# A change to a kernel

A Trainium2 kernel in Tile. Each change is traced through the code before it is run; then its result is given, and at the end why.

## The inputs

From the reference program:

~~~python
D_MODEL = 1024
BATCH = 1
SEQ = 256
DEPTH = 1
MOBA_HEADS = 8
MOBA_HEAD_DIM = 64
MOBA_BLOCK = 256
MOBA_TOPK = 3
MOBA_Q_CHUNK = 16
MOBA_WIDTH = MOBA_HEADS * MOBA_HEAD_DIM
DIFF_HEADS = 4
DIFF_HEAD_DIM = 64
DIFF_Q_BLOCK = 128
DIFF_WIDTH = DIFF_HEADS * 2 * DIFF_HEAD_DIM
N_BRANCHES = 2
IN_COLS = 3 * MOBA_WIDTH + 3 * DIFF_WIDTH + N_BRANCHES * D_MODEL
D_FF = -(-8 * D_MODEL // (3 * 256)) * 256
NORM_EPS = 1e-6
SUBLN_EPS = 1e-5
ALIBI_MAX_BIAS = 8.0
NEG = -1e30
kernel_name = 'hybrid_moba_diffattn_gated_sandwich_block'
_drawn_inputs = setup_inputs
def setup_inputs(seed: int = 0) -> dict:
    key = jax.random.key(seed)
    ks = jax.random.split(key, 17)
    L, D = DEPTH, D_MODEL
    def normal(k, shape, scale):
        return jax.random.normal(k, shape, dtype=jnp.float32) * scale
    def gain(k, n):
        return 1.0 + normal(k, (L, n), 0.05)
    return {
        'x': normal(ks[0], (BATCH, SEQ, D), 1.0),
        'norm_mix_pre_g': gain(ks[1], D),
        'w_in': normal(ks[2], (L, D, IN_COLS), D ** -0.5),
        'w_branch_a': normal(ks[3], (L, MOBA_WIDTH, D), MOBA_WIDTH ** -0.5),
        'w_branch_b': normal(ks[4], (L, DIFF_WIDTH, D), DIFF_WIDTH ** -0.5),
        'lam_q1': normal(ks[5], (L, DIFF_HEAD_DIM), 0.1),
        'lam_k1': normal(ks[6], (L, DIFF_HEAD_DIM), 0.1),
        'lam_q2': normal(ks[7], (L, DIFF_HEAD_DIM), 0.1),
        'lam_k2': normal(ks[8], (L, DIFF_HEAD_DIM), 0.1),
        'diff_subln_g': gain(ks[9], 2 * DIFF_HEAD_DIM),
        'w_out': normal(ks[10], (L, D, D), D ** -0.5),
        'norm_mix_post_g': gain(ks[11], D),
        'norm_ffn_pre_g': gain(ks[12], D),
        'w_gate': normal(ks[13], (L, D, D_FF), D ** -0.5),
        'w_up': normal(ks[14], (L, D, D_FF), D ** -0.5),
        'w_down': normal(ks[15], (L, D_FF, D), D_FF ** -0.5),
        'norm_ffn_post_g': gain(ks[16], D),
    }
def setup_inputs(seed=0):
    import zlib
    import numpy as np
    out = dict(_drawn_inputs(seed))
    spreads = {}
    factors = {}
    for name, (base, spread) in spreads.items():
        noise = np.random.default_rng([zlib.crc32(name.encode()), seed]).standard_normal(out[name].shape)
        drawn = base * np.exp(spread * noise) if base else spread * noise
        out[name] = __import__('jax').numpy.asarray(drawn.astype(out[name].dtype))
    for name, factor in factors.items():
        out[name] = (out[name] * factor).astype(out[name].dtype)
    return out
~~~

## The kernel

This version passes the check below. Parts that the changes do not touch are left out, as marked.

~~~python
import math
from contextlib import ExitStack
import numpy as np
import concourse.bass as bass
import concourse.tile as tile
from concourse import mybir
from concourse.masks import make_identity
from concourse._compat import with_exitstack
import concourse._compat as _compat
def _quiet(msg, *args, **kwargs):
    pass
_compat.warn_once_per_call_stack = _quiet
_compat.log.warn_once_per_call_stack = _quiet
F32 = mybir.dt.float32
F32R = mybir.dt.float32r
BF16 = mybir.dt.bfloat16
AF = mybir.ActivationFunctionType
OP = mybir.AluOpType
AX = mybir.AxisListType
P = 128
D = 1024
S = 256
NT = S // P
KT = D // P
HD = 64
NPAIR = 8
DFF = 2816
NFF = DFF // P
NORM_EPS = 1e-6
SUBLN_EPS = 1e-5
LAM_INIT = 0.8 - 0.6 * math.exp(-0.3 * 0)
MASK = -1e30
GROUPS = [2, 0, 1, 5, 3, 4, 6, 7, 8, 9]
AHEAD = 4
MAN = 14
RAMP = [1,1,1,1,1,1,1,2,2,2,2,2,3,3,4,4]
NST = 2
SMW = 12
MOBA = [25,31,36,42]
DIFF = [48,54,60,66]
RBW = 4
WB = 5
RB = 7
NWARM = 13
NAT = 4
UNITS = [("R", 4), ("W", 6), ("R", 10), ("W", 12), ("R", 16), ("W", 18)]
def _slopes():
    n = 12
    sl = [float(np.float32(2.0 ** (-8.0 * i / n))) for i in range(1, n + 1)]
    diff = [2, 5, 8, 11]
    moba = [i for i in range(n) if i not in diff]
    return [sl[i] for i in moba] + [sl[i] for i in diff]
@with_exitstack
def tile_hybrid_block(
# ... lines 55 to 68 left out
    norm_ffn_pre_g: bass.AP,
    w_gate: bass.AP,
    w_up: bass.AP,
    w_down: bass.AP,
    norm_ffn_post_g: bass.AP,
    out: bass.AP,
):
    nc = tc.nc
    PSUM = bass.MemoryType.PSUM
    ctx.enter_context(tc.manual_schedule(engines={mybir.EngineType.PE, mybir.EngineType.SP}))
    const = ctx.enter_context(tc.tile_pool(name="const", bufs=1))
    wpool = ctx.enter_context(tc.tile_pool(name="wpool", bufs=WB))
    work = ctx.enter_context(tc.tile_pool(name="work", bufs=2))
    psum = ctx.enter_context(tc.tile_pool(name="psum", bufs=1, space=PSUM))
    def page(i, name, dt=F32):
        return const.tile([P, 1024], dt, tag=f"g{i}", name=name)
    turn = []
    def ps(tag):
        if tag == "s":
            turn.append(tag)
            tag = "s" + "ab"[len(turn) % 2]
        return psum.tile([P, 512], F32, tag=tag, bufs={"acc": 4}.get(tag, 1), name=tag)
    gran, jobs, job_of, extra, place = {}, [], {}, [], {}
    raw_order, page_order, raw_home, free = [], [], [], []
    cur = dict(raw=0, page=0, job=0, extra=0)
    there = []
    def raw_of(views, a, home="raw", name=None, behind=None):
        return dict(views=views, a=a, uses=0, home=home, there=False, pair=(), more=(), name=name, behind=behind)
    def rows(w, r0, nr, c0, ncol):
        return w[0, r0:r0 + nr * P, c0:c0 + ncol].rearrange("(a p) c -> p a c", p=P)
    def raw1(w, r0, nr, c0, ncol):
        return raw_of([(slice(0, ncol), rows(w, r0, nr, c0, ncol))], nr)
    def touch(r):
        if not r["there"]:
            r["there"] = True
            (page_order if r["home"] == "page" else raw_order).append(r)
    def use(*rs):
        for r in rs:
            touch(r)
            r["uses"] += 1
    def release(*rs):
        for r in rs:
            r["uses"] -= 1
            if not r["uses"] and r["home"] == "page":
                free.append(r["page"])
        load_raws()
    def add_job(fn, keys=()):
        jobs.append(fn)
        for k in keys:
            job_of[k] = len(jobs)
    def load_raw(r):
        if r["home"] == "page":
            r["page"] = free.pop(0)
            t = page(r["page"], "wpage")
        else:
            t = wpool.tile([P, 1024], F32, tag="raw", name="wraw", bufs=RB)
            raw_home.append(r)
        r["flat"] = t
        r["tile"] = t.rearrange("p (a c) -> p a c", a=r["a"])
        cur[r["home"]] += 1
        there.append(r["name"])
    def load_raws():
        while cur["raw"] < len(raw_order) and (len(raw_home) < RB or not raw_home[-RB]["uses"]):
            load(raw_order[cur["raw"]])
        while cur["page"] < len(page_order) and free and page_order[cur["page"]]["behind"] in (None, *there):
            load(page_order[cur["page"]])
    def load(r):
        load_raw(r)
        for c, v in r["views"]:
            nc.sync.dma_start(r["tile"][:, :, c], v)
        for n in range(max(len(q["more"]) for q in r["pair"]) if r["pair"] else 0):
            for q in r["pair"]:
                nc.gpsimd.dma_start(q["tile"], q["more"][n], accum_op=OP.add)
    def granule(n):
        g = gran[n]
        if g["hi"] is None:
            if n in place:
                g["hi"], g["lo"] = place[n]()
            else:
                g["hi"] = wpool.tile([P, 1024], F32R, tag="hi", name="whi")
                g["lo"] = wpool.tile([P, 1024], F32R, tag="lo", name="wlo")
        return g
    HALF = [slice(0, 512), slice(512, 1024)]
    def split_part(n, c, copy=None):
        g = granule(n)
        src, hi, lo = [t[:, c] for t in (g["raw"]["flat"], g["hi"], g["lo"])]
        if copy is None:
            nc.scalar.activation(hi, src, AF.Copy)
        else:
            copy(hi, src)
        nc.vector.tensor_tensor(lo, src, hi.bitcast(F32), op=OP.subtract)
        release(g["raw"])
    def new_gran(n, r):
        gran[n] = dict(raw=r, a=r["a"], hi=None, lo=None)
    def job_split(n, r, halves=None):
        if n not in gran:
            new_gran(n, r)
        if halves is None:
            use(r)
            add_job(lambda: split_part(n, slice(0, 1024)), [(n, 0), (n, 1)])
        for h in halves or ():
            use(r)
            add_job(lambda h=h: split_part(n, HALF[h]), [(n, h)])
    def split_to(n):
        while cur["job"] < min(n, len(jobs)):
            cur["job"] += 1
            jobs[cur["job"] - 1]()
    def W(n):
        g = gran[n]
        return [t.rearrange("p (a c) -> p a c", a=g["a"]) for t in (g["hi"], g["lo"])]
    def mm3(dst, l, r, start, stop, **kw):
        (lh, ll), (rh, rl) = l, r
        nc.tensor.matmul(dst, lh, rh, start=start, stop=False, **kw)
        nc.tensor.matmul(dst, lh, rl, start=False, stop=False, **kw)
        nc.tensor.matmul(dst, ll, rh, start=False, stop=stop, **kw)
    def split(src, hi, lo, scale=None):
        if scale is None:
            nc.scalar.activation(hi, src, AF.Copy)
            nc.vector.tensor_tensor(lo, src, hi.bitcast(F32), op=OP.subtract)
        else:
            nc.scalar.activation(hi, src, AF.Copy, scale=scale)
            nc.vector.scalar_tensor_tensor(lo, src, scale, hi.bitcast(F32), op0=OP.mult, op1=OP.subtract)
    for g in GROUPS:
        for kc in range(4):
            job_split(("p", g, kc), raw1(w_in, kc * 2 * P, 2, g * 512, 512), (0, 1))
    mix_order = [("ab", 0), ("ab", 1), ("ab", 2), ("z", 0), ("ab", 3), ("z", 1), ("ab", 4), ("z", 2), ("ab", 5),
                 ("ab", 6), ("ab", 7), ("z", 3)]
    zr = [raw1(w_out, k * P, 1, 0, 1024) for k in range(KT)]
    for n, i in mix_order:
        if n == "z":
            job_split((n, i), zr[i])
        elif i % 2 == 0:
            for s, w in enumerate((w_branch_a, w_branch_b)):
                job_split((n, i // 2, s), raw1(w, 0, 4, i * P, 256))
    for h in range(2):
        for k in range(4, KT):
            job_split(("z", k), zr[k], (h,))
    nr = {(nm, kc): raw1(w, kc * 2 * P, 2, 0, NAT * P) for nm, w in (("gn", w_gate), ("un", w_up)) for kc in range(4)}
    for kc in range(2):
        new_gran(("gn", kc), nr["gn", kc])
        for j in range(2):
            use(nr["gn", kc])
            extra.append((("gn", kc), HALF[j]))
    for kc in range(2, 4):
        job_split(("gn", kc), nr["gn", kc], (0, 1))
    job_split(("un", 0), nr["un", 0], (0, 1))
    NTAIL = 4
    dr = [raw1(w_down, f * P, 1, 0, 1024) for f in range(NFF)]
    for f in range(NFF):
        dr[f]["name"] = ("d", f)
    wsum, sjobs = {}, []
    def job_add(dst, a, b):
        use(a, b)
        touch(dst)
        def f():
            nc.vector.tensor_tensor(dst["flat"], a["flat"], b["flat"], op=OP.add)
            release(a, b)
        add_job(f)
    def job_more(r):
        add_job(lambda: nc.gpsimd.dma_start(r["tile"], r["then"], accum_op=OP.add))
    def raws_of_W(f):
        def v(w, k0, i):
            return rows(w, (k0 + 2 * i) * P, 2, f * P, 512)
        def two(*wk, behind=None):
            p = [raw_of([(slice(0, 512), v(*wk[0], i))], 2, "page", behind=behind) for i in range(2)]
            for i in range(2):
                p[i]["more"] = [v(*x, i) for x in wk[1:]]
            p[1]["pair"] = p if wk[1:] else ()
            return p
        first = f == UNITS[1][1]
        b = {"11": two((w_gate, 0), behind=("d", 0) if first else None),
             "T1": two((w_gate, 0), (w_up, 0), behind=("d", 1) if first else None),
             "T3": two((w_up, 0), (w_up, 4), behind=("d", 1) if first else None),
             "22": two((w_up, 4), behind=("d", 3) if first else None), "21": two((w_gate, 4))}
        b["T2"] = b["T4"] = b["11"]
        for i in range(2):
            b["11"][i]["then"] = v(w_gate, 4, i)
        return b
    def units_before(i):
        k, f0 = UNITS[i]
        if i == 0:
            return list(range(NAT))
        kb, fb = UNITS[i - 1]
        return list(range(fb, fb + (4 if kb == "W" else 2)))
    sjobs = [raw_of([], 2, "page") for i in range(4)]
    def s_jobs(*ns):
        def f():
            if ns[0] == 0:
                use(*sjobs)
            for n in ns:
                add_job(lambda n=n: s_step(n))
        return [f]
    def plan_W(i):
        zs = [("z", f) for f in units_before(i)]
        if len(zs) == 2:
            return ["11", "T1", "T2", zs[0], "22", "T3"] + \
                (["21", zs[1], "T4"] if i < len(UNITS) - 1 else ["21", "T4", zs[1]])
        return ["11", "T1", "T2", zs[0], "22", zs[1], "T3", zs[2], "21"] + \
            ([zs[3], "T4"] if i < len(UNITS) - 1 else ["T4", zs[3]])
    for ui, (kind, f0) in enumerate(UNITS):
        if kind == "R":
            rr = [raw_of([(slice(0, 256), rows(w_gate, 2 * kc * P, 2, f0 * P, 256)),
                          (slice(256, 512), rows(w_up, 2 * kc * P, 2, f0 * P, 256))], 2) for kc in range(4)]
            todo = [lambda kc=kc: job_split(("r", f0, kc), rr[kc]) for kc in range(4)]
            if ui == 0:
                uns = [lambda kc=kc: job_split(("un", kc), nr["un", kc]) for kc in range(1, 4)]
                todo = uns[0:1] + s_jobs(0) + uns[1:2] + s_jobs(1) + uns[2:3] + s_jobs(2, 3, 4, 5) + todo[0:2] + \
                    s_jobs(6) + todo[2:3] + s_jobs(7, 8) + todo[3:4]
            todo += [lambda i=i: job_split(("d", i), dr[i]) for i in units_before(ui)]
        else:
            b, todo = raws_of_W(f0), []
            for n in ("11", "T1", "T3", "22", "21"):
                for r in b[n]:
                    touch(r)
            for n in plan_W(ui):
                if n[0] == "z":
                    todo.append(lambda f=n[1]: job_split(("d", f), dr[f]))
                    continue
                for i in range(2):
                    if n == "T1":
                        todo.append(lambda i=i: job_split(("T1", f0, i), b["T1"][i]))
                        todo.append(lambda i=i: job_add(b["T2"][i], b["11"][i], b["T3"][i]))
                    else:
                        todo.append(lambda n=n, i=i: job_split((n, f0, i), b[n][i]))
                    if n == "T2":
                        todo.append(lambda i=i: job_more(b["T2"][i]))
        for f in todo:
            f()
    for f in range(NFF - NTAIL, NFF):
        job_split(("d", f), dr[f])
    active = []
    def run(slots, ahead, starts={}):
        need = [max([job_of[h] for h in s["need"] if h in job_of], default=0) for s in slots]
        for i, s in enumerate(slots):
            split_to(max(need[:i + 1 + ahead(i)], default=0))
            for th in starts.get(i, []):
                active.append(th)
            s["pe"]()
            for f in s.get("post", []):
                f()
            for th in list(active) if not s.get("short") else ():
                try:
                    next(th)
                except StopIteration:
                    active.remove(th)
    def granules_ahead(slots, n, most, late):
        def f(i):
            j, seen = i + 1, set()
            while j < len(slots) and j - i <= most:
                seen |= {x for x, _ in slots[j]["need"]} - {x for x, _ in slots[i]["need"]}
                if len(seen) > n - (i >= len(slots) - late):
                    break
                j += 1
            return j - i - 1
        return f
    E = mybir.EngineType
    order = tc.manual_schedule(engines={E.Activation, E.DVE, E.Pool})
    order.__enter__()
    grow = const.tile([17, P], F32, tag="grow", name="grow")
    warm = const.tile([P, 2 * P], BF16, tag="warm", name="warm")
    nc.vector.memset(warm, 0.0)
    first = work.tile([P, 1], F32, tag="zs", name="first")
    nc.vector.memset(first, 0.0)
    nc.scalar.activation(first, first, AF.Copy)
    xt = const.tile([P, NT, D], F32, tag="xt", name="xt")
    def load_x(k0, n):
        cs = slice(k0 * P, (k0 + n) * P)
        nc.sync.dma_start(xt[:, :, cs], x[0, :, cs].rearrange("(t p) c -> p t c", p=P))
    def load_raw_parts(i):
        r = raw_order[i]
        load_raw(r)
        v = r["views"][0][1]
        return [lambda a=a: nc.sync.dma_start(r["tile"][:, a, :], v[:, a, :]) for a in range(r["a"])]
    nc.sync.dma_start(grow[0:8, :], norm_mix_pre_g.rearrange("o (k p) -> (o k) p", p=P))
    load_x(0, 1)
    parts = load_raw_parts(0)
    parts[0]()
    load_x(1, 1)
    parts[1]()
    load_x(2, 2)
    for f in load_raw_parts(1):
        f()
    load_x(4, 2)
    for f in load_raw_parts(2):
        f()
    load_x(6, 2)
    load_raws()
    ident = const.tile([P, P], F32, tag="ident", name="ident")
    make_identity(nc, ident)
    mhalf = const.tile([P, 1], F32, tag="mhalf", name="mhalf")
    nc.gpsimd.memset(mhalf, -0.5)
    ones = const.tile([P, P], F32, tag="ones", name="ones")
    nc.gpsimd.memset(ones, 1.0)
    def keep_warm(n, b=None):
        b = ps("t") if b is None else b
        for _ in range(n):
            nc.tensor.matmul(b[:, 0:2 * P], warm[:, 0:P], warm, start=True, stop=True)
    wb = ps("pv")
    keep_warm(NWARM, wb)
    gT = const.tile([P, 17], F32, tag="gT", name="gT")
    def gains(a, b):
        pg = ps("t")
        nc.tensor.transpose(pg[:, 0:b - a], grow[a:b, :], ident[a:b, a:b])
        nc.vector.tensor_copy(gT[:, a:b], pg[:, 0:b - a])
    def rstd(ms, n, eps, pool_tag, second=None):
        e = work.tile([P, 2], F32, tag="rs_e", name="rs_e", bufs=4)
        r = const.tile([P, 2], F32, tag=pool_tag, name=pool_tag) if pool_tag else \
            work.tile([P, 2], F32, tag="rs_r", name="rs_r", bufs=4)
        if second is None:
            nc.vector.tensor_scalar(e[:, 0:n], ms, eps, None, op0=OP.add)
        else:
            nc.vector.scalar_tensor_tensor(e[:, 0:n], ms, eps, second, op0=OP.add, op1=OP.add)
        nc.gpsimd.tensor_tensor(r[:, 0:n], e[:, 0:n], mhalf.to_broadcast([P, n]) if n > 1 else mhalf, op=OP.pow)
        return r
    def mean_sq(src, dst):
        scr = work.tile([P, D], BF16, tag="scr", name="scr", bufs=1)[:, 0:src.shape[1]]
        nc.scalar.activation(scr, src, AF.Square, scale=1.0 / math.sqrt(D), accum_out=dst)
    def row_bcast(r, dst):
        b = ps("t")
        for t in range(NT):
            dg = work.tile([P, P], F32, tag="dg", name="dg")
            nc.vector.tensor_scalar(dg, ident, r[:, t:t + 1], None, op0=OP.mult)
            nc.tensor.matmul(b[:, t * P:(t + 1) * P], ones, dg, start=True, stop=True)
        nc.vector.tensor_copy(dst, b[:, 0:S])
    hTh = const.tile([P, KT, S], F32R, tag="hTh", name="hTh")
    hTl = const.tile([P, KT, S], F32R, tag="hTl", name="hTl")
    def x_T(k):
        b = ps("s")
        for t in range(NT):
            nc.tensor.transpose(b[:, t * P:(t + 1) * P], xt[:, t, k * P:(k + 1) * P], ident)
        return b
    def x_split(k, b):
        split(b[:, 0:S], hTh[:, k, :], hTl[:, k, :], scale=gT[:, k:k + 1])
    gains(0, 8)
    b0 = x_T(0)
    keep_warm(3, wb)
    nc.scalar.activation(hTh[:, 0, :], b0[:, 0:S], AF.Copy, scale=gT[:, 0:1])
    split_part(("p", GROUPS[0], 0), HALF[0], copy=nc.vector.tensor_copy)
    cur["job"] = 1
    nc.vector.scalar_tensor_tensor(hTl[:, 0, :], b0[:, 0:S], gT[:, 0:1], hTh[:, 0, :].bitcast(F32), op0=OP.mult,
                                   op1=OP.subtract)
    def second():
        b1 = x_T(1)
        x_split(1, b1)
        split_to(2)
    def x_thread():
        nxt = x_T(2)
        for k in range(2, KT):
            b, nxt = nxt, x_T(k + 1) if k + 1 < KT else None
            x_split(k, b)
            yield
    ms1 = const.tile([P, 2, 2], F32, tag="ms1", name="ms1")
    R1 = const.tile([P, S], F32, tag="R1", name="R1")
    rs1 = []
    def norm_thread():
        for h in range(2):
            for t in range(NT):
                mean_sq(xt[:, t, h * 512:(h + 1) * 512], ms1[:, h, t:t + 1])
                yield
        rs1.append(rstd(ms1[:, 0, :], 2, NORM_EPS, "rs1", second=ms1[:, 1, :]))
        for _ in range(RBW):
            yield
        row_bcast(rs1[0], R1)
    slopes = _slopes()
    bias_ = [page(i, "bias").rearrange("p (h q) -> p h q", h=4) for i in range(3)]
    kt_ = [[page(3 + 2 * v + i, "kbd", F32R).rearrange("p (a m q) -> p a m q", a=2, m=2) for i in range(2)]
           for v in range(2)]
    kbd = [[kt_[v][p // 2][:, p % 2, :, :] for v in range(2)] for p in range(4)]
    def bias_thread():
# ... lines 438 to 440 left out
      nd = work.tile([P, S], F32, tag="fv", name="nd")
# ... lines 442 to 449 left out
    lam = const.tile([P, 2], F32, tag="lam", name="lam")[:, 0:1]
    def small_thread():
        lv = work.tile([P, 4, HD], F32, tag="fv", name="lv")
# ... lines 453 to 458 left out
        lp = work.tile([P, 2, HD], F32, tag="lp", name="lp", bufs=1)
        nc.vector.tensor_tensor(lp, lv[:, 0:2, :], lv[:, 2:4, :], op=OP.mult)
        lsum = work.tile([P, 2], F32, tag="rs_e", name="lsum", bufs=4)
        nc.vector.tensor_reduce(lsum, lp, axis=AX.X, op=OP.add)
        lexp = work.tile([P, 2], F32, tag="rs_r", name="lexp", bufs=4)
# ... lines 464 to 469 left out
    qT = {}
    vh, vl = [page(7 + v, "vhl", F32R).rearrange("p (t c) -> p t c", t=NT) for v in range(2)]
    dv = page(9, "dv").rearrange("p (t c) -> p t c", t=NT)
    gate_ = [page(10 + i, "gate").rearrange("p (c s q) -> p c s q", c=2, s=2) for i in range(4)]
    gate = [gate_[c // 2][:, c % 2, :, :] for c in range(KT)]
    def ev_q(base):
        def f(c, a):
            q = work.tile([P, S], F32, tag="qf", name="q", bufs=2)
            nc.vector.tensor_tensor(q, a, R1, op=OP.mult)
            qhl = work.tile([P, 2, S], F32R, tag="q", name="q", bufs=6)
            qT[base + c] = (qhl[:, 0, :], qhl[:, 1, :])
            split(q, *qT[base + c])
        return f
    def ev_k(c, a):
        kf = work.tile([P, S], F32, tag="qf", name="kf", bufs=2)
        nc.vector.tensor_tensor(kf, a, R1, op=OP.mult)
        for m in range(2):
            r = slice(m * HD, (m + 1) * HD)
            split(kf[r, :], *[k[r, m, :] for k in kbd[c]])
    def ev_mv(t, a):
        split(a, vh[:, t, :], vl[:, t, :], scale=rs1[0][:, t:t + 1])
    def ev_dv(t, a):
        nc.scalar.activation(dv[:, t, :], a, AF.Copy, scale=rs1[0][:, t:t + 1])
    def ev_gate(base, s):
        def f(c, a):
            nc.vector.tensor_tensor(gate[base + c][:, s, :], a, R1, op=OP.mult)
        return f
    def group_T(g, evac):
        acc, out_ = [], []
        def pe(kc, i):
            if kc == 0:
                acc.extend(ps("acc") for _ in range(2))
            w = W(("p", g, kc))
            for c, j in [(c, j) for c in (2 * i, 2 * i + 1) for j in range(2)]:
                k = kc * 2 + j
                mm3(acc[c][:, 0:S], [t[:, j, c * P:(c + 1) * P] for t in w],
                    (hTh[:, k, :], hTl[:, k, :]), start=k == 0, stop=k == KT - 1)
        for kc in range(4):
            for i in range(2):
                need = [(("p", g, kc), j) for j in range(2)]
                post = [lambda c=c: evac(c, acc[c][:, 0:S]) for c in (2 * i, 2 * i + 1)] if kc == 3 else []
                out_.append(dict(pe=lambda kc=kc, i=i: pe(kc, i), need=need, post=post))
        return out_
    late = []
    def group_N(g, evac, first=False):
        acc, out_ = [], []
        def pe(kc, i):
            if not acc:
                acc.extend(ps("acc") for _ in range(NT))
            by_k = first and kc < 3
            tj = [(t, i) for t in range(NT)] if by_k else [(i, j) for j in range(2)]
            for n in range(3):
                for t, j in tj:
# ... lines 523 to 525 left out
                    l, r = [(hTh, wh), (hTl, wh), (hTh, wl)][n]
                    nc.tensor.matmul(acc[t], l[:, k, ts_], r, start=k == 0 and n == 0,
                                     stop=k == KT - 1 and n == 2)
                if first and kc == i == n == 0:
                    second()
        for kc in range(4):
            for i in range(2):
                n = ("p", g, kc)
                need = [(n, i)] if first and kc < 3 else [(n, 0), (n, 1)]
                done = [i] if kc == 3 and not first else []
                post = [lambda t=t: evac(t, acc[t]) for t in done]
                out_.append(dict(pe=lambda kc=kc, i=i: pe(kc, i), need=need, post=post))
        if first:
            late.append(lambda: [evac(t, acc[t]) for t in range(NT)])
        return out_
    yh, yl = {}, {}
    for nm in "ab":
        yh[nm], yl[nm] = [page(14 + 2 * "ab".index(nm) + v, f"y{nm}", F32R).rearrange("p (k q) -> p k q", k=4)
                          for v in range(2)]
    def maps(p):
        sb, es, rcs = {}, {}, {}
        for t in (1, 0):
            n = P * (t + 1)
            sb[t] = ps("s")
            mm3(sb[t][:, 0:2 * n], [q[:, t * P:(t + 1) * P] for q in qT[p]], [k[:, :, 0:n] for k in kbd[p % 4]],
                start=True, stop=True)
        yield
        for t in (1, 0):
            yield
            n = P * (t + 1)
            e = work.tile([P, 2, S], F32, tag="e", name="e", bufs=4)
            nmx = work.tile([P, 2], F32, tag="nmx", name="nmx", bufs=4)
            sm = work.tile([P, 2], F32, tag="sm", name="sm", bufs=4)
            rc = work.tile([P, 2], F32, tag="rc", name="rc", bufs=4)
            for m in range(2):
                h = 2 * p + m if p < 4 else 8 + p - 4
                nc.vector.tensor_tensor_reduce(e[:, m, 0:n], sb[t][:, m * n:(m + 1) * n], bias_[h // 4][:, h % 4, S - n:S],
                                               op0=OP.add, op1=OP.min, scale=-0.125, scalar=3e38,
                                               accum_out=nmx[:, m:m + 1])
# ... lines 565 to 569 left out
    def moba(p):
# ... lines 571 to 580 left out
        for kt in range(NT):
            nq = NT - kt
            b = ps("t" if kt == 0 else "pv")[:, 0:2 * nq * P].rearrange("p (m q) -> p m q", m=2)
            for m in range(2):
                for t in range(kt, NT):
                    nc.tensor.transpose(b[:, m, (t - kt) * P:(t - kt + 1) * P], es[t][:, m, kt * P:(kt + 1) * P],
                                        ident)
            pt.append(b)
        pp = []
        for kt in range(NT):
            yield
            nq = NT - kt
            h = work.tile([P, 2, nq * P], F32R, tag=f"ph{kt}", name="ph", bufs=1)
            l = work.tile([P, 2, nq * P], F32R, tag=f"pl{kt}", name="pl", bufs=1)
            split(pt[kt], h, l)
            pp.append((h, l))
        yield
        yield
# ... lines 599 to 606 left out
    def diff(p):
# ... lines 608 to 625 left out
        aT = work.tile([P, 3 * P], F32, tag="ph0", name="aT", bufs=1)
# ... lines 627 to 633 left out
        ms = work.tile([P, 2], F32, tag="dms", name="dms", bufs=2)
        scr = work.tile([P, P], BF16, tag="scr", name="dscr", bufs=1)
# ... lines 636 to 641 left out
        yn = work.tile([P, S], F32, tag="pl0", name="yn", bufs=1)
# ... lines 643 to 650 left out
        split(b[:, 0:S], yh["b"][:, hd, :], yl["b"][:, hd, :], scale=gT[:, 16:17])
    slots = group_N(2, ev_mv, first=True) + group_T(0, ev_q(0)) + group_T(1, ev_k)
    slots[8]["post"] = late
    slots += group_N(5, ev_dv) + group_T(3, ev_q(4)) + group_T(4, ev_k)
    for s in range(2):
        for g in range(2):
            slots += group_T(6 + 2 * s + g, ev_gate(4 * g, s))
    starts = {0: [x_thread()], NST: [norm_thread()], 8: [bias_thread()], 7: [small_thread()]}
    for p in range(4):
        starts[MOBA[p]] = [moba(p)]
        starts[DIFF[p]] = [diff(4 + p)]
    run(slots[:MAN], lambda i: RAMP[i], starts)
    order.__exit__(None, None, None)
    run(slots[MAN:], lambda i: AHEAD, {i - MAN: v for i, v in starts.items()})
    while active:
        for th in list(active):
# ... lines 667 to 670 left out
    def post_gain(v):
        g = const.tile([P, D], F32, tag="gp", name="gp")
        nc.sync.dma_start(g, bass.AP(tensor=v.tensor, offset=v.offset, ap=[[0, P], [1, D]]))
        return g
    gp1 = post_gain(norm_mix_post_g)
    mT = [[page((0, 1, 2, 7)[2 * v + i], "mT", F32R).rearrange("p (k q) -> p k q", k=4) for v in range(2)]
          for i in range(2)]
    free.extend([8, 9])
    side = ["s", "s", "t", "pv"]
    def sig(c):
        nc.scalar.activation(gate[c], gate[c], AF.Sigmoid)
    def ab_slots(c):
        bank = []
        def pe(s):
            if s == 0:
                bank.append(ps(side[c % 4]))
            wh, wl = [v[:, :, (c % 2) * P:(c % 2 + 1) * P] for v in W(("ab", c // 2, s))]
            nm = "ab"[s]
            for k in range(4):
                mm3(bank[0][:, s * S:(s + 1) * S], (wh[:, k, :], wl[:, k, :]),
                    (yh[nm][:, k, :], yl[nm][:, k, :]), start=k == 0, stop=k == 3)
        def post():
            pr = work.tile([P, 2, S], F32, tag="e", name="pr", bufs=4)
            nc.vector.tensor_tensor(pr.rearrange("p a q -> p (a q)"), bank[0],
                                    gate[c].rearrange("p a q -> p (a q)"), op=OP.mult)
            mg = work.tile([P, S], F32, tag="mg", name="mg")
            nc.vector.tensor_tensor(mg, pr[:, 0, :], pr[:, 1, :], op=OP.add)
            split(mg, *[m[:, c % 4, :] for m in mT[c // 4]])
        return [dict(pe=lambda: pe(0), need=[(("ab", c // 2, 0), 0)], post=[lambda: sig(c + 1)] if c + 1 < KT else []),
                dict(pe=lambda: pe(1), need=[(("ab", c // 2, 1), 0)], post=[post])]
    def out_part(z, name, lhs, ks, t, hf, last, pieces=None):
        for k in ks:
            for c0, c1, bank in pieces or z[t]:
                if c0 // 512 == hf:
                    mm3(bank[:, 0:c1 - c0], lhs(k, t), [v[:, 0, c0:c1] for v in W((name, k))],
                        start=k == 0, stop=k == last)
    zb = []
    def z_slots(name, k, lhs, last):
        def pe(hf):
            if not zb:
                zb.extend([(0, 512, ps("acc")), (512, 1024, ps("acc"))] for _ in range(NT))
                if name == "d":
                    zb[1][1:] = [(512, 768, zb[1][1][2]), (768, 1024, ps("pv"))]
            for t in range(NT):
                out_part(zb, name, lhs, [k], t, hf, last)
        return [dict(pe=lambda h=h: pe(h), need=[((name, k), h)]) for h in range(2)]
    def z_tail(name, ks, lhs, t, last):
        if name == "d" and t == 1:
            return [dict(pe=lambda i=i: out_part(zb, name, lhs, ks[2 * i:2 * i + 2], t, 0, last),
                         need=[((name, k), 0) for k in ks[2 * i:2 * i + 2]]) for i in range(2)] + \
                   [dict(pe=lambda i=i: out_part(zb, name, lhs, ks, t, 1, last, [zb[t][1 + i]]),
                         need=[((name, k), 1) for k in ks]) for i in range(2)]
        return [dict(pe=lambda h=h, i=i: out_part(zb, name, lhs, ks[2 * i:2 * i + 2], t, h, last),
                     need=[((name, k), h) for k in ks[2 * i:2 * i + 2]]) for h in range(2) for i in range(2)]
    def m_of(k, t):
        return [m[:, k % 4, t * P:(t + 1) * P] for m in mT[k // 4]]
    zgs = []
    def in_pages(*i):
        return lambda: [page(j, "wextra", F32R) for j in i]
    def in_free():
        return [page(free.pop(0), "wextra", F32R) for i in range(2)]
    def z7():
        zgs.extend(page(i, "zg") for i in (5, 6))
        return [page(j, "wextra", F32R) for j in (3, 4)]
    place[("z", 7)] = z7
    place[("gn", 0)], place[("gn", 1)] = in_pages(10, 11), in_pages(12, 13)
    for f in range(NFF - NTAIL, NFF):
        place[("d", f)] = in_free
    sig(0)
    slots = []
    for n, i in mix_order:
        slots += ab_slots(i) if n == "ab" else z_slots("z", i, m_of, KT - 1)
    def post_norm(zt, gp, eps, zg):
        ms = work.tile([P, 4], F32, tag="pms", name="pms", bufs=2)
        n = len(zt)
        e = work.tile([P, 2], F32, tag="rs_e", name="rs_e", bufs=4)[:, 0:1]
        r = work.tile([P, 2], F32, tag="rs_r", name="rs_r", bufs=4)
        def piece(i):
            c0, c1, bank = zt[i]
            z = bank[:, 0:c1 - c0]
            scr = work.tile([P, 512], BF16, tag="scr", name="scr", bufs=1)
# ... lines 752 to 755 left out
            nc.vector.tensor_tensor(zg[:, c0:c1], z, gp[:, c0:c1], op=OP.mult)
            if i == n - 2 and i == 0:
                nc.vector.tensor_scalar(ms[:, 3:4], ms[:, 0:1], eps, None, op0=OP.add)
            elif i == n - 2:
                nc.vector.scalar_tensor_tensor(ms[:, 3:4], ms[:, 0:1], eps, ms[:, 1:2], op0=OP.add, op1=OP.add)
        return piece, r, zg
    h2h = const.tile([P, KT, S], F32R, tag="hTh", name="h2h")
    h2l = const.tile([P, KT, S], F32R, tag="hTl", name="h2l")
    ms2 = const.tile([P, 2], F32, tag="ms1", name="ms2")
    def add_x(xout, zg, r, xin, c0, c1):
        nc.vector.scalar_tensor_tensor(xout[:, c0:c1], zg[:, c0:c1], r[:, 0:1], xin[:, c0:c1], op0=OP.mult, op1=OP.add)
    def x2_T(t, k0, n):
        b = ps("t" if k0 % 4 == 0 else "pv")
        for k in range(k0, k0 + n):
            nc.tensor.transpose(b[:, (k - k0) * P:(k - k0 + 1) * P], xt[:, t, k * P:(k + 1) * P], ident)
        ts_ = slice(t * P, (t + 1) * P)
        for k in range(k0, k0 + n):
            nc.scalar.activation(h2h[:, k, ts_], b[:, (k - k0) * P:(k - k0 + 1) * P], AF.Copy, scale=gT[:, 8 + k:9 + k])
        for k in range(k0, k0 + n):
            nc.vector.scalar_tensor_tensor(h2l[:, k, ts_], b[:, (k - k0) * P:(k - k0 + 1) * P], gT[:, 8 + k:9 + k],
                                           h2h[:, k, ts_].bitcast(F32), op0=OP.mult, op1=OP.subtract)
    def split_extra():
        split_part(*extra[cur["extra"]])
        cur["extra"] += 1
# ... lines 780 to 782 left out
    def norm2(t):
        pn.append(post_norm(zb[t], gp1, NORM_EPS, zgs[t]))
        pn[t][0](0)
    def c0():
        pn[0][0](1)
        for c in range(0, D, 256):
            add_x(xt[:, 0, :], pn[0][2], pn[0][1], xt[:, 0, :], c, c + 256)
# ... lines 790 to 793 left out
    def split_next():
        split_to(cur["job"] + 1)
# ... lines 796 to 798 left out
    t1[3]["post"] = [lambda: pn[1][0](1)]
    run(slots + t0, lambda i: AHEAD if i < len(slots) else 8)
    order = tc.manual_schedule(engines={E.Activation, E.DVE, E.Pool})
    order.__enter__()
# ... lines 803 to 805 left out
    def x2(c):
        add_x(xt[:, 1, :], pn[1][2], pn[1][1], xt[:, 1, :], c * 256, (c + 1) * 256)
    def nat(bank, nm, t, ks):
        ts_ = slice(t * P, (t + 1) * P)
        for k in ks:
            mm3(bank, (h2h[:, k, ts_], h2l[:, k, ts_]), [v[:, k % 2, :] for v in W((nm, k // 2))],
                start=k == 0, stop=k == KT - 1)
# ... lines 813 to 836 left out
    eps3 = const.tile([P, 2], F32, tag="lam", name="eps3")
# ... lines 838 to 840 left out
    def f_of(f, t):
        return fT[f, t]
    def f_T(fvs, f0, n, tag):
        def pe():
# ... lines 845 to 849 left out
            h, l = [work.tile([P, 512], F32R, tag="q", name="fT", bufs=6) for _ in range(2)]
            for i, t, j in w:
                c = (i * n + j) * P
                fT[f0 + j, t] = [v[:, c:c + P] for v in (h, l)]
            nc.scalar.activation(h, b, AF.Copy)
            yield
            nc.vector.tensor_tensor(l, b, h.bitcast(F32), op=OP.subtract)
        def start():
            th = pe()
            next(th)
            active.append(th)
        return dict(pe=start, need=[], short=True)
    Sp = [page(14 + i, "S", F32R).rearrange("p (r k q) -> p r k q", r=2, k=4) for i in range(4)]
    def A(t, kh):
        return lambda k: [v[:, 4 * kh + k, t * P:(t + 1) * P] for v in (h2h, h2l)]
    def R_(r):
        return lambda k: [Sp[2 * v + r // 2][:, r % 2, k, :] for v in range(2)]
    def s_step(n):
        full = [r["flat"].rearrange("p (k q) -> p k q", k=4) for r in sjobs[0:2]]
        sf = [r["flat"].rearrange("p (r k q) -> p r k q", r=2, k=4) for r in sjobs[2:4]]
        a = [[full[kh][:, :, t * P:(t + 1) * P] for kh in range(2)] for t in range(NT)]
        r1, r2, r3, r4 = [sf[r // 2][:, r % 2, :, :] for r in range(4)]
        if n < 2:
            nc.vector.tensor_tensor(full[n], h2h[:, 4 * n:4 * n + 4, :].bitcast(F32),
                                    h2l[:, 4 * n:4 * n + 4, :].bitcast(F32), op=OP.add)
        elif n < 6:
            d, x, y, op = [(r1, a[1][0], a[1][1], OP.subtract), (r2, r1, a[0][0], OP.subtract),
                           (r3, a[0][0], a[1][0], OP.subtract), (r4, a[0][1], r2, OP.add)][n - 2]
            nc.vector.tensor_tensor(d, x, y, op=op)
        elif n < 8:
            split(sjobs[n - 4]["flat"], *[Sp[2 * v + n - 6].rearrange("p r k q -> p (r k q)") for v in range(2)])
        elif n == 8:
            release(*sjobs)
    def block(bank, a, n, f0, kp, start, stop):
        w = W((n, f0, kp))
        for j in range(2):
            k = 2 * kp + j
            mm3(bank, a(k), [v[:, j, :] for v in w], start=start and k == 0, stop=stop and k == 3,
                skip_group_check=True)
    def unit_W(ui, f0, ring):
        st, made = {}, {}
        banks = dict(zip("acb", ring))
        def bank(n):
            if n not in st:
                st[n] = ps(banks[n])
            return st[n]
        def slots_of(n, bk, a, start, post):
            return [dict(pe=lambda kp=kp: block(bank(bk), a, n, f0, kp, start, True), need=[((n, f0, kp), 0)],
                         post=[lambda: active.append(post())] if kp else []) for kp in range(2)]
        def copy(n, tag, bk, **kw):
            def f():
                made[n] = work.tile([P, 512], F32, tag=tag, name=n, **kw)
                nc.scalar.activation(made[n], st[bk], AF.Copy)
                yield
            return f
        def u1():
            nc.vector.tensor_tensor(made["v5"], made["v5"], st["a"], op=OP.subtract)
            yield
        def u0():
            u = made["s2"]
            nc.vector.tensor_tensor(u, st["c"], u, op=OP.subtract)
            yield
        def g0():
            g = made["s1"]
            nc.vector.tensor_tensor(g, st["b"], g, op=OP.add)
            yield
            nc.scalar.activation(g, g, AF.Silu, scale=rs2[:, 0:1])
            yield
            u = made["s2"]
            nc.vector.tensor_tensor(u, u, g, op=OP.mult)
        def g1():
            g = made["g1"] = work.tile([P, 512], F32, tag="e", name="g1", bufs=4)
            nc.scalar.activation(g, st["a"], AF.Silu, scale=rs2[:, 1:2])
            yield
            nc.vector.tensor_tensor(g, g, made["v5"], op=OP.mult)
        how = {"11": ("a", A(0, 0), True, copy("s1", "ph0", "a", bufs=1)),
               "T1": ("c", R_(0), True, copy("v5", "pl0", "c", bufs=1)),
               "T2": ("a", R_(1), False, copy("s2", "e", "a", bufs=4)), "22": ("c", R_(3), False, u0),
               "T3": ("a", R_(2), False, u1), "21": ("b", A(0, 1), True, g0), "T4": ("a", A(1, 1), False, g1)}
        sl = [s for n in plan_W(ui) for s in (z_slots("d", n[1], f_of, NFF - 1) if n[0] == "z" else slots_of(n, *how[n]))]
        return sl, [lambda tag: f_T({0: lambda: made["s2"]}, f0, 4, tag), lambda tag: f_T({1: lambda: made["g1"]}, f0, 4, tag)]
    def unit_R(f0, ring):
        st = []
        def pe(kc, t):
            if not st:
                st.extend(dict(b=ps(n)) for n in ring[0:2])
            w = W(("r", f0, kc))
            for j in range(2):
                k = 2 * kc + j
                mm3(st[t]["b"], [v[:, k, t * P:(t + 1) * P] for v in (h2h, h2l)], [v[:, j, :] for v in w],
                    start=k == 0, stop=k == KT - 1)
        def done(t):
            g = st[t]["f"] = work.tile([P, 512], F32, tag="e", name="fr", bufs=4)[:, 0:256]
            nc.scalar.activation(g, st[t]["b"][:, 0:256], AF.Silu, scale=rs2[:, t:t + 1])
            yield
            nc.vector.tensor_tensor(g, st[t]["b"][:, 256:512], g, op=OP.mult)
        sl = [dict(pe=lambda kc=kc, t=t: pe(kc, t), need=[(("r", f0, kc), 0)],
                   post=[lambda t=t: active.append(done(t))] if kc == 3 else []) for kc in range(4) for t in range(NT)]
        return sl, f_T({t: (lambda t=t: st[t]["f"]) for t in range(NT)}, f0, 2, ring[2])
    def nat_slots():
        def pe(kc, t):
            if not fu:
                fu.extend([ps("t"), ps("pv")])
            nat(fu[t], "un", t, (2 * kc, 2 * kc + 1))
        return [dict(pe=lambda kc=kc, t=t: pe(kc, t), need=[(("un", kc), 0), (("un", kc), 1)])
                for kc in range(4) for t in range(NT)]
    def nat_mul(t):
        nc.vector.tensor_tensor(fgs[t], fu[t], fgs[t], op=OP.mult)
    zb.clear()
    fgs = []
    def nat_silu(t):
        g = work.tile([P, NAT * P], F32, tag="e", name="fgs", bufs=4)
        nc.scalar.activation(g, fg[t], AF.Silu, scale=rs2[:, t:t + 1])
        fgs.append(g)
    slots = nat_slots()
    for t in range(NT):
        slots[t]["post"] = [lambda t=t: nat_silu(t)]
        slots[t - NT]["post"] = [lambda t=t: nat_mul(t)]
    left = [lambda _, t=t: f_T({t: lambda: fgs[t]}, 0, 4, "pv" if t else "t") for t in range(NT)]
    for i, (kind, f0) in enumerate(UNITS):
        ring = [("sa", "sb", "t")[(i + j) % 3] for j in range(3)]
        if kind == "R":
            zs = [s for f in units_before(i) for s in z_slots("d", f, f_of, NFF - 1)]
            sl, tr = unit_R(f0, ring)
            sl += zs[0:3] + [tr] + zs[3:]
            new = []
        else:
            sl, new = unit_W(i, f0, ring)
        if left:
            sl = sl[0:2] + [left[0](ring[2])] + sl[2:4] + [left[1](ring[2])] + sl[4:]
        slots += sl
        left = new
    tail = list(range(NFF - NTAIL, NFF))
    t0 = z_tail("d", tail, f_of, 0, NFF - 1)
    t1 = z_tail("d", tail, f_of, 1, NFF - 1)
    pn = []
    def norm3(t):
        pn.append(post_norm(zb[t], gp2, eps3[:, t:t + 1], zgs[t]))
        pn[t][0](0)
    def finish(t):
        piece, r, zg = pn[t]
        piece(len(zb[t]) - 1)
        for c0, c1 in ((0, 384), (384, 768), (768, 1024)):
            add_x(zg, zg, r, xt[:, t, :], c0, c1)
            nc.sync.dma_start(out[0, t * P:(t + 1) * P, c0:c1], zg[:, c0:c1])
    t0[1]["post"] = [lambda: norm3(0)]
    t0[3]["post"] = [lambda: finish(0)]
    t1[1]["post"] = [lambda: norm3(1)]
    t1[2]["post"] = [lambda: pn[1][0](1)]
    t1[3]["post"] = [lambda: finish(1)]
    ring = [("sa", "sb", "t")[(len(UNITS) + j) % 3] for j in range(3)]
    slots[-1:] = [left[0](ring[2])] + slots[-1:]
    slots += t0[0:1] + [left[1](ring[2])] + t0[1:] + t1
    run(slots, granules_ahead(slots, WB - 1, 6, 16))
    order.__exit__(None, None, None)
_INS = ['x', 'norm_mix_pre_g', 'w_in', 'w_branch_a', 'w_branch_b', 'lam_q1', 'lam_k1', 'lam_q2', 'lam_k2',
        'diff_subln_g', 'w_out', 'norm_mix_post_g', 'norm_ffn_pre_g', 'w_gate', 'w_up', 'w_down',
        'norm_ffn_post_g']
def kernel(**inputs):
    import concourse.bacc as _bacc
    from concourse.bass_utils import run_bass_kernel_spmd as _run
    nc = _bacc.Bacc("TRN2", target_bir_lowering=False, num_devices=1)
    arrays, args = {}, []
    for name in _INS:
        a = np.ascontiguousarray(inputs[name])
        arrays[f"in_{name}_dram"] = a
        args.append(nc.dram_tensor(f"in_{name}_dram", a.shape, mybir.dt.from_np(a.dtype), kind="ExternalInput").ap())
    args.append(nc.dram_tensor("out_0_dram", (1, S, D), F32, kind="ExternalOutput").ap())
    with tile.TileContext(nc) as tc:
        tile_hybrid_block(tc, *args)
    r = _run(nc, [arrays], core_ids=[0])
    return r.results[0]["out_0_dram"]
~~~

## The check

Each version is built for the chip and then run in the instruction-level simulator with its race detector on. The run must end, and the outputs must be finite and agree with the reference within bounds. A version can fail by a data race, a semaphore race, a deadlock, NaN or inf, wrong values, a read of memory that it has not written, or a refusal by the build. The simulator fills memory that was never written with NaN and refuses most reads of bytes that still belong to an earlier tile. Tile gives a tile its slot at its first write; tiles of one tag take their slots in the order in which the code first writes them, while other ready work may be reordered; a deadlock over slots is found when the kernel is built. The race detector takes semaphore waits and drains, with what follows from them, as order. Queue order serves between TensorE's matmuls and transposes, except in the row-tile case below; on another engine it does not order a compute instruction's write after an earlier compute instruction's read, whatever the distance. It also counts as data races, when nothing orders them, two engines on one PSUM bank and 32-partition quadrant, reads included; two matmuls from different row tiles of one tiling mode into one bank and quadrant; and two Pool instructions in which different Q7 cores both read or both write the same 16 partitions, the cores being counted from each operand's start partition. A wait on an engine's compute instruction covers its earlier compute instructions. Most reads of SBUF or PSUM bytes last written under another tensor's name are refused, padding included.

## Change 1, to the kernel above

~~~diff
--- before.py
+++ after.py
@@ -236,10 +236,14 @@
             p[1]["pair"] = p if wk[1:] else ()
             return p
         first = f == UNITS[1][1]
-        b = {"11": two((w_gate, 0), behind=("d", 0) if first else None),
-             "T1": two((w_gate, 0), (w_up, 0), behind=("d", 1) if first else None),
-             "T3": two((w_up, 0), (w_up, 4), behind=("d", 1) if first else None),
-             "22": two((w_up, 4), behind=("d", 3) if first else None), "21": two((w_gate, 4))}
+        if first:
+            b = {"11": two((w_gate, 0), behind=("d", 1)), "12": two((w_up, 0), behind=("d", 1)),
+                 "T1": [raw_of([], 2, "page") for i in range(2)], "22": two((w_up, 4), behind=("d", 3)),
+                 "21": two((w_gate, 4))}
+            b["T3"] = b["12"]
+        else:
+            b = {"11": two((w_gate, 0)), "T1": two((w_gate, 0), (w_up, 0)), "T3": two((w_up, 0), (w_up, 4)),
+                 "22": two((w_up, 4)), "21": two((w_gate, 4))}
         b["T2"] = b["T4"] = b["11"]
         for i in range(2):
             b["11"][i]["then"] = v(w_gate, 4, i)
@@ -260,11 +264,9 @@
         return [f]
     def plan_W(i):
         zs = [("z", f) for f in units_before(i)]
-        if len(zs) == 2:
-            return ["11", "T1", "T2", zs[0], "22", "T3"] + \
-                (["21", zs[1], "T4"] if i < len(UNITS) - 1 else ["21", "T4", zs[1]])
-        return ["11", "T1", "T2", zs[0], "22", zs[1], "T3", zs[2], "21"] + \
-            ([zs[3], "T4"] if i < len(UNITS) - 1 else ["T4", zs[3]])
+        if i == len(UNITS) - 1:
+            return ["11", "T1", "T2", *zs[:-1], "22", "21", "T3", zs[-1], "T4"]
+        return ["11", "T1", "T2", *zs[0:-1:2], "22", *zs[1:-1:2], "T3", "21", zs[-1], "T4"]
     for ui, (kind, f0) in enumerate(UNITS):
         if kind == "R":
             rr = [raw_of([(slice(0, 256), rows(w_gate, 2 * kc * P, 2, f0 * P, 256)),
@@ -274,9 +276,15 @@
                 uns = [lambda kc=kc: job_split(("un", kc), nr["un", kc]) for kc in range(1, 4)]
                 todo = uns[0:1] + s_jobs(0) + uns[1:2] + s_jobs(1) + uns[2:3] + s_jobs(2, 3, 4, 5) + todo[0:2] + \
                     s_jobs(6) + todo[2:3] + s_jobs(7, 8) + todo[3:4]
-            todo += [lambda i=i: job_split(("d", i), dr[i]) for i in units_before(ui)]
+            ds = [lambda i=i: job_split(("d", i), dr[i]) for i in units_before(ui)]
+            if ui == 0:
+                first = raws_of_W(UNITS[1][1])
+                add1 = [lambda i=i: job_add(first["T1"][i], first["11"][i], first["12"][i]) for i in range(2)]
+                ds[2:3] += add1[0:1]
+                ds += add1[1:2]
+            todo += ds
         else:
-            b, todo = raws_of_W(f0), []
+            b, todo = raws_of_W(f0) if ui > 1 else first, []
             for n in ("11", "T1", "T3", "22", "21"):
                 for r in b[n]:
                     touch(r)
@@ -290,8 +298,12 @@
                         todo.append(lambda i=i: job_add(b["T2"][i], b["11"][i], b["T3"][i]))
                     else:
                         todo.append(lambda n=n, i=i: job_split((n, f0, i), b[n][i]))
-                    if n == "T2":
+                    if n == "11" and ui == 1:
+                        todo.append(lambda i=i: job_add(b["T3"][i], b["12"][i], b["22"][i]))
+                    if n == "T2" and ui == len(UNITS) - 1:
                         todo.append(lambda i=i: job_more(b["T2"][i]))
+                    if n == "21" and ui < len(UNITS) - 1:
+                        todo.append(lambda i=i: job_add(b["T4"][i], b["T2"][i], b["21"][i]))
         for f in todo:
             f()
     for f in range(NFF - NTAIL, NFF):
@@ -997,8 +1009,7 @@
     t1[1]["post"] = [lambda: norm3(1)]
     t1[2]["post"] = [lambda: pn[1][0](1)]
     t1[3]["post"] = [lambda: finish(1)]
-    ring = [("sa", "sb", "t")[(len(UNITS) + j) % 3] for j in range(3)]
-    slots[-1:] = [left[0](ring[2])] + slots[-1:]
+    slots[-2:] = [left[0](ring[2])] + slots[-2:]
     slots += t0[0:1] + [left[1](ring[2])] + t0[1:] + t1
     run(slots, granules_ahead(slots, WB - 1, 6, 16))
     order.__exit__(None, None, None)
~~~

### Trace

1. Hunks in order.
- `raws_of_W`: the first W unit (f=6) gets page raws 11, 12, an empty T1, 22 and 21, with T3 being 12. Later units keep their accumulating DMAs.
- `plan_W`: both length branches are merged, and the last unit is reordered.
- Unit 0 R: two `job_add` calls, T1 = 11 + 12, go among the d0..d3 splits.
- Unit 1 W: takes its raws from `first`.
- Job list: T3 = 12 + 22 in unit 1, `job_more` only in the last unit, and T4 = T2 + 21 by VectorE elsewhere.
- Tail: the recomputed `ring` goes, and the last transposes use the loop's final ring. `left[0]` moves ahead of two slots.

2. Names. Does `first` clash? Inside `raws_of_W` it is a local bool. Outside it is bound at ui=0 and read at ui=1. The add1 lambdas run in `for f in todo: f()` at ui=0, and `job_add` captures the raws as parameters. The later `first = work.tile(...)` comes after all of these, so nothing sees the wrong object.
`ds[2:3] += add1[0:1]` gives d0, d1, d2, add0, d3; `ds += add1[1:2]` appends add1.

3. Values in unit 1. Job order: add0 and add1 (T1[i] = 11[i]+12[i]); 11[0] split, T3[0] = 12[0]+22[0]; the same for i=1; T1[0] split, T2[0] = 11[0]+T3[0]; the same for i=1; T2 splits; d4; 22; T3; 21[i] split then T4[i] = T2[i]+21[i]; d5; T4 splits.
T1 reads 12 before it is overwritten, 11 is split before T2 overwrites it, and T2 is split before T4 overwrites it. The sums are gate0+up0, up0+up4, gate0+up0+up4 and that plus gate4, as before. For ui=3 the T4 add is the same. For ui=5 `job_more` still adds `v(w_gate, 4, i)` after T2's split, and no VectorE add follows because of `ui < len(UNITS) - 1`. No term is doubled or lost.

4. Does T1, with no views, get written before its first read? `load` runs no DMA for it, and `load_raw` sets `flat`. `job_add` writes all 1024 columns before `job_split(("T1",...))` reads them. Its page's earlier owner was released first. This closes on `nc.vector.tensor_tensor(dst["flat"], ...)`.
In-place adds have fp32 SBUF operands in identical start partitions, which VectorE allows. ACT reads (the hi copies) against the later VectorE overwrite are distinct instructions on the same tiles, for which Tile derives semaphores.

5. Use counts, all taken at plan time. 11: T1 add, split, T2 add, T2 split, T4 add, T4 split = 6 uses and 6 releases. 12: T1 add, T3 add, T2 add, T3 split = 4. 22: add and split = 2. 21: split and add = 2. T1: one. A page returns to `free` only after its last reader is emitted.

6. Can a page be missing when a job reads `["flat"]`? Order in `page_order`: four sjobs, then 11[0], 12[0], T1[0], 11[1], 12[1], T1[1], 22[0], 22[1], 21[0], 21[1]. Until T1[0]'s split nothing of the unit is released, so 8 pages must be held at once. How many exist? The refill of `free` is partly in left-out lines. The passing tail pops two pages for each of d18..d21 through `in_free`; those are never returned, so the pool holds at least 8 at that time, and no printed line of the final run adds pages beyond `release`.
The four sjobs are released at step 8, before d0's job. So 8 suffice for 11, 12, T1 and 22. With 8, the 21 pages come when the T1s are released, well before their job.
`behind`: 11 and 12 need d1 loaded, and add0 follows d2's split. 22 needs d3 loaded, and its first reader follows d3's split. Each raw is loaded before its own job, and `load_raws` tries pages after raws. This closes.

7. Does the d18..d21 placement still find pages? Those jobs follow every W job, T4 included, and T4's split releases the last pages. Eight are free, as before.

8. `plan_W`. Each W unit follows an R unit, so zs has two entries. For i=1 and 3 the list is 11, T1, T2, z0, 22, T3, 21, z1, T4, with `zs[1:-1:2]` empty: identical to the former order. For i=5: 11, T1, T2, z16, 22, 21, T3, z17, T4. Jobs and slots both come from `plan_W`, so granule order agrees and the hi/lo rotation of five still holds: at most four new granules beside the current one, by `granules_ahead(slots, WB - 1, 6, 16)`.

9. Banks in unit 5: `ring` = t, sa, sb, so a=t, c=sa, b=sb. T2's copy to s2 reads t in T2's last slot. Then 22 adds to sa after v5 was copied, and 21 starts a group on sb. T3 adds onto t without a start, and 21's `first_mm` clears only bank sb: the Trainium skill's PSUM page puts the zero region at one bank by the quadrants written. T3's u1 reads t, z17 passes, then T4 adds to t. No group is cut.

10. Threads at 21 before T3. 22's last slot: u0 writes s2. 21's last slot: g0 adds st["b"] to s1. T3 kp0: Silu. T3 kp1: u1 on v5, and g0's final product into s2. z17's two slots follow, then `left[0]` transposes s2. All producers are emitted first.

11. Tail bank. Dropping the recomputed ring moves the transposes from t to sb. Bank t now still holds T4's open sum when `left[0]` runs, so t would be wrong here; sb's only reader, g0's add, is already emitted. `left[0]` copies h at once and subtracts l in T4 kp0's slot. T4 kp1 appends g1 and runs its Silu; t0[0] runs the product; then `left[1]` transposes g1 through a new sb tile, after every reader of the former one. t0[0] needs only t=0 entries, written by `left[0]`, and t1 comes later. f_T's inside is partly left out, but its printed yields fix this order.

12. Tag q has six buffers, two per f_T: the last `left[0]` and `left[1]` reuse the tiles of the W12 transposes, whose z slots d12..d15 lie in unit 4. Tag e: s2 and g1 overwrite tiles read earlier. No wait points forward, so no slot cycle appears.

13. No fault was found. The riskiest new access is the first unit's page pressure, eight held pages at `job_add(b["T3"][i], b["12"][i], b["22"][i])`, closed by the tail's `free.pop(0)` demand for the same eight. Next is bank sb for `left[0]`, closed by g0's earlier add. The forecast is a pass, with some doubt left by the omitted page refills.

Verdict before the run: it passes the check (chance of passing: 86 in 100).

### Result

The version passed the check. It also gave the right result on a Trainium2 chip.

## Why change 1 passed

A near version deadlocked:

~~~text
DeadlockException: Deadlock detected!
Tile t_4077 (needed by I-4078, InstMatmult from kernel.py::861) is waiting for a slot of tag 't' (without tag= or offset=, a tile's tag is its name) of pool 'psum' (bufs=1); all of that tag's slots are held by t_3915.
If the tiles on a line above must be live at the same time, raise bufs= for their tag or give some of them another tag.
  line 1030, in kernel: with tile.TileContext(nc) as tc:
~~~

From that version to this one:

~~~diff
--- before.py
+++ after.py
@@ -1010,5 +1010,4 @@
     t1[2]["post"] = [lambda: pn[1][0](1)]
     t1[3]["post"] = [lambda: finish(1)]
-    ring = [("sa", "sb", "t")[(len(UNITS) + j) % 3] for j in range(3)]
     slots[-2:] = [left[0](ring[2])] + slots[-2:]
     slots += t0[0:1] + [left[1](ring[2])] + t0[1:] + t1
~~~

The riskiest place is the tail. The change puts the last unit's first transpose slot ahead of both T4 slots with `slots[-2:] = [left[0](ring[2])] + slots[-2:]`. For i=5 the loop gives ring t, sa, sb, and `banks = dict(zip("acb", ring))` makes bank a tag t. That tile collects 11, T2, T3 and then T4, and g1 reads it only after T4's second slot.

The near version recomputed the ring with `len(UNITS)`, which gives sa, sb, t, so `ring[2]` was t. The transposes then needed a new tile in a one-buffer tag whose holder waits for T4, while TensorE, under `manual_schedule`, has T4 behind those transposes. The message names tag 't', bufs=1, and its one slot, held by t_3915. Its line 861 is line 849 of the kernel before the change, inside `f_T`, so the waiting InstMatmult is a transpose there. In the code the last tile of tag t before `left[0]` is the last unit's `st["a"]`.

Without that line `ring[2]` is sb. Bank b's only reader, `nc.vector.tensor_tensor(g, st["b"], g, op=OP.add)`, is emitted in 21's last slot, before T3, so the slot can be freed without T4. The rule is in the code (one buffer per tag, fixed TensorE order) and the message. In the passing kernel before the change `left[0]` on t stood after both T4 slots and g1's Silu.

The trace in hindsight. Steps 9 to 11 decided it: a=t, c=sa, b=sb for the last unit, sb free once g0 has added, and t still needed by T4. Step 11 said t "would be wrong here"; the near version's deadlock confirms that, though step 11 did not name the way it fails. The recount holds: 6 uses of 11, 4 of 12, 2 each of 22 and 21, one of T1, and eight pages held at once. Step 6 inferred the free pages from the tail's `free.pop(0)`, since the refills are partly left out, and step 11 relied on the printed yields of f_T. The pass settles both for this kernel; the chip run gave the right result.

To carry over. When a slot is moved earlier in a fixed TensorE order, check that the one-buffer PSUM tag it takes is not held by an accumulation whose remaining matmuls now come after it.
